# A change to a kernel

A Trainium2 kernel in Tile. Each change is traced through the code before it is run; then its result is given, and at the end why.

## The inputs

From the reference program:

~~~python
D_MODEL = 1024
BATCH = 1
SEQ = 1024
DEPTH = 2
CTX_LEN = 256
GRID_W = 64
N_EVEN = (DEPTH + 1) // 2
N_ODD = DEPTH // 2
NORM_EPS = 1e-6
F32 = jnp.float32
LRU_WIDTH = D_MODEL
LRU_HEADS = 8
LRU_HEAD_DIM = LRU_WIDTH // LRU_HEADS
LRU_CONV = 4
LRU_C = 8.0
S5_WIDTH = D_MODEL // 2
S5_GROUP = 16
S5_GROUPS = S5_WIDTH // S5_GROUP
S5_STATE = 64
S5_DT_MIN = 1e-3
S5_DT_MAX = 1e-1
EVEN_SPLITS = (LRU_WIDTH, 2 * LRU_WIDTH, 2 * LRU_WIDTH + S5_WIDTH)
EVEN_IN = 2 * LRU_WIDTH + 2 * S5_WIDTH
EVEN_MIX = LRU_WIDTH + S5_WIDTH
MLA_HEADS = 8
MLA_Q_RANK = 384
MLA_KV_RANK = 256
MLA_NOPE = 128
MLA_ROPE = 64
MLA_V = 128
MLA_WIDTH = MLA_HEADS * MLA_V
MLA_SPLITS = (MLA_Q_RANK, MLA_Q_RANK + MLA_KV_RANK, MLA_Q_RANK + MLA_KV_RANK + MLA_ROPE)
MLA_IN = MLA_Q_RANK + MLA_KV_RANK + MLA_ROPE + MLA_WIDTH
MLA_SCALE = 1.0 / math.sqrt(MLA_NOPE + MLA_ROPE)
ROPE_AXIS = MLA_ROPE // 2
ROPE_BASE = 10000.0
Q_BLOCK = 128
kernel_name = 'hybrid_rglru_s5_mla_prefix_dit'
~~~

The reference program's inputs, by name, type and shape:

~~~text
x: float32 [1, 1024, 1024]
c: float32 [1, 1024]
ctx: float32 [1, 256, 1024]
c_ctx: float32 [1024]
norm_g: float32 [2, 1024]
mod_w: float32 [2, 1024, 3072]
mod_b: float32 [2, 3072]
ev_w_in: float32 [1, 1024, 3072]
lru_conv_w: float32 [1, 4, 1024]
lru_conv_b: float32 [1, 1024]
lru_wr: float32 [1, 2, 8, 128, 128]
lru_br: float32 [1, 2, 1024]
lru_wi: float32 [1, 2, 8, 128, 128]
lru_bi: float32 [1, 2, 1024]
lru_lam: float32 [1, 2, 1024]
s5_lam_re: float32 [1, 2, 32, 64]
s5_lam_im: float32 [1, 2, 32, 64]
s5_log_dt: float32 [1, 2, 32, 64]
s5_b_re: float32 [1, 2, 32, 64, 16]
s5_b_im: float32 [1, 2, 32, 64, 16]
s5_c_re: float32 [1, 2, 32, 16, 64]
s5_c_im: float32 [1, 2, 32, 16, 64]
s5_d: float32 [1, 32, 16]
s5_glu_w: float32 [1, 512, 512]
s5_glu_b: float32 [1, 512]
ev_w_out: float32 [1, 1536, 1024]
mla_w_in: float32 [1, 1024, 1728]
mla_q_norm: float32 [1, 384]
mla_w_uq: float32 [1, 384, 1536]
mla_kv_norm: float32 [1, 256]
mla_w_ukv: float32 [1, 256, 2048]
mla_w_out: float32 [1, 1024, 1024]
final_g: float32 [1024]
~~~

## The kernel

This version passes the check below. Parts that the changes do not touch are left out, as marked.

~~~python
import math
from contextlib import ExitStack
import numpy as np
import concourse.bass as bass
import concourse.tile as tile
from concourse import mybir
F32 = mybir.dt.float32
F32R = mybir.dt.float32r
AF = mybir.ActivationFunctionType
ALU = mybir.AluOpType
PSUM = bass.MemoryType.PSUM
DRAM = bass.MemoryType.DRAM
NCTX, NLAT, NT = 256, 1024, 1280
BLK = ((0, 256), (256, 512), (768, 512))
SEG = ((0, 256, 1), (256, 1024, 0))
CH, NCH = 8, 160
EXT = NCH + 32
MAGIC = 1.5 * 2.0 ** 23
TWO_PI = float(np.float32(6.283185))
ONE_PI = TWO_PI / 2
INV_2PI = 1.0 / (2.0 * math.pi)
C1 = 6.28125
C2 = float(np.float32(np.round((2 * math.pi - C1) * 2 ** 21) / 2 ** 21))
C3 = 2 * math.pi - C1 - C2
EPS = 1e-6
SCALE = 1.0 / math.sqrt(192.0)
def shape_constants():
# ... lines 28 to 36 left out
    c = np.arange(NCH)[None, :]
    tau = np.where(d == 0, c, np.where(c < 32, 31 - c, 191 - c)).astype(np.float32)
    dmask = np.zeros((4, 2, 16, 16), np.float32)
    dmask[:, 0] = np.eye(16)
    inv = np.float32(10000.0) ** (-np.arange(0, 32, 2, dtype=np.float32) / np.float32(32))
    t = np.arange(NLAT)
    row = (t // 64).astype(np.float32)[:, None] * inv
    col = (t % 64).astype(np.float32)[:, None] * inv
    cosr, sinr = [], []
    for a in (row, col):
        cosr += [np.cos(a).T, np.cos(a).T]
        sinr += [-np.sin(a).T, np.sin(a).T]
    cosr, sinr = np.concatenate(cosr, 0), np.concatenate(sinr, 0)
    rope = np.stack([np.concatenate([cosr, cosr], 0), np.concatenate([sinr, sinr], 0)], 1)
    return {
# ... lines 52 to 57 stand in the diff
            lru_wi, lru_bi, lru_lam, s5_lam_re, s5_lam_im, s5_log_dt, s5_b_re, s5_b_im, s5_c_re, s5_c_im,
            s5_d, s5_glu_w, s5_glu_b, ev_w_out, mla_w_in, mla_q_norm, mla_w_uq, mla_kv_norm, mla_w_ukv,
            mla_w_out, final_g):
    def chan(a):
        return a.reshape(*a.shape[:-1], -1, 128)
    def wtiles(w, n=128):
        k, m = w.shape
        return w.reshape(k // 128, 128, m // n, n).transpose(2, 1, 0, 3)
    def states(a):
        return a[0].transpose(0, 2, 1).reshape(128, 32)
    out = {}
    out["xT"] = np.concatenate([ctx[0], x[0]], 0).T.reshape(8, 128, NT)
# ... lines 70 to 76 left out
    out["w_in"] = wtiles(ev_w_in[0])
    out["lru"] = np.concatenate([
# ... lines 79 to 82 left out
    out["gate_w"] = np.stack([lru_wr[0], lru_wi[0]], 1).reshape(4, 8, 128, 128).transpose(1, 2, 0, 3)
# ... lines 84 to 104 left out
class Kernel:
    def __init__(self, ctx, tc, t):
        self.tc, self.nc, self.t = tc, tc.nc, t
        self.const = ctx.enter_context(tc.tile_pool(name="const", bufs=1))
        self.dram = ctx.enter_context(tc.tile_pool(name="dram", bufs=1, space=DRAM))
        self.n = 0
        self.last = self.extra = None
        self.vk = "g", 3
    def pool(self, name, side="left"):
        return self.tc.alloc_tile_pool(name=name, bufs=1, side=side, reuse_waits="tile")
    def tl(self, pool, shape, tag, bufs, dtype=F32):
        self.n += 1
        return pool.tile(shape, dtype, name=f"{tag}_{self.n}", tag=tag, bufs=bufs)
    def big(self, shape=(128, NT), dtype=F32, name="b"):
        self.n += 1
        return self.slots.tile(list(shape), dtype, name=f"{name}_{self.n}", tag="big", bufs=11)
    def far(self, shape=(128, NT), dtype=F32, name="f"):
        self.n += 1
        return self.rslots.tile(list(shape), dtype, name=f"{name}_{self.n}", tag="far", bufs=16)
    def more(self, shape=(128, NT), dtype=F32, name="m"):
        if self.extra is None:
            return self.big(shape, dtype, name)
        self.n += 1
        return self.extra.tile(list(shape), dtype, name=f"{name}_{self.n}", tag="more", bufs=7)
    def bslot(self, shape=(128, NT), dtype=F32, name="s"):
        self.n += 1
        return self.bp.tile(list(shape), dtype, name=f"{name}_{self.n}", tag="b", bufs=8)
    def bank(self, shape, tag, bufs):
        n = math.prod(shape[1:])
        p = self.tl(self.ps, [128, 512], tag, bufs)[:, 0:n]
        if len(shape) == 2:
            return p
        names = "abc"[:len(shape) - 1]
        return p.rearrange(f"p ({' '.join(names)}) -> p {' '.join(names)}", **dict(zip(names, shape[1:])))
    def split(self, raw, pool, tag, bufs, shape):
        nc = self.nc
        self.n += 1
        hi = pool.tile(shape, F32R, name=f"{tag}_hi_{self.n}", tag=tag + "h", bufs=bufs)
        nc.scalar.copy(hi, raw)
        lo = pool.tile(shape, F32R, name=f"{tag}_lo_{self.n}", tag=tag + "l", bufs=bufs)
        nc.vector.tensor_sub(lo, raw, hi.bitcast(F32))
        return hi, lo
    def weights(self, src, k, n=128):
        return self.weight_parts(self.raw_weights(src, k, n))
    def raw_weights(self, src, k, n=128):
        self.n += 1
        raw = self.wp.tile([128, k, n], F32, name=f"wraw_{self.n}", tag="wraw", bufs=1)
        self.nc.sync.dma_start(raw, src)
        return raw
    def weight_parts(self, raw):
        return self.split(raw, self.wp, "w", 2, list(raw.shape))
# ... lines 156 to 159 left out
    def mm3(self, out, w, x, start, stop):
        mm = self.nc.tensor.matmul
        mm(out, w[0], x[0], start=start, stop=False)
        mm(out, w[0], x[1], start=False, stop=False)
        mm(out, w[1], x[0], start=False, stop=stop)
    def table(self, *a, **k):
        if self.last is None:
            self.last = self.nc.scalar.activation(*a, **k)
        else:
            with self.tc.issue_after(self.last.ins):
                self.last = self.nc.scalar.activation(*a, **k)
# ... lines 171 to 176 left out
    def set_const(self):
# ... lines 178 to 182 left out
        self.half_pi = c.tile([128, 1], F32, name="half_pi")
# ... lines 184 to 192 left out
    def mod_load(self, runs, alloc):
        nc, t = self.nc, self.t
        tiles = []
        for j in range(4):
            m = alloc([128, 2, 512], name="mw")
            c0 = 0
            for layer, part, k0, nk in runs:
                a = part * 1024 + 128 * k0
                nc.sync.dma_start(m[:, :, c0:c0 + 128 * nk],
                                  t["mod_w"][layer, 256 * j:256 * j + 256, a:a + 128 * nk].rearrange("(a p) c -> p a c", a=2))
                c0 += 128 * nk
            tiles.append(m)
        return tiles
    def mod_unit(self, runs, tiles, alloc, tag="s5", bufs=2):
        nc = self.nc
        pm = self.bank([128, 512], tag, bufs)
        for kt in range(8):
            g = 32 * (kt % 4)
            nc.tensor.matmul(pm[g:g + 32, :], self.cs[:, kt, :], tiles[kt // 2][:, kt % 2], start=(kt < 4), stop=(kt >= 4))
        row = alloc([128, 512], name="mrow")
        nc.vector.tensor_copy(row, pm)
        pt = self.bank([128, 4, 2], tag, bufs)
        for cc in range(4):
            nc.tensor.matmul(pt[:, cc], row[:, 128 * cc:128 * cc + 128], self.sel, start=True, stop=True)
        c0 = 0
        for layer, part, k0, nk in runs:
            for i in range(2):
                nc.vector.tensor_add(self.mod[layer, part][:, i, k0:k0 + nk], pt[:, c0:c0 + nk, i],
                                     self.mod_b[:, layer, part, k0:k0 + nk])
            c0 += nk
# ... lines 223 to 229 left out
        for ps, s, z in banks:
            nc.scalar.activation(r[:, s:s + z], ps, AF.Ln, bias=self.eps, scale=1.0 / n)
        for ps, s, z in banks:
# ... lines 233 to 239 left out
    def column_sums(self, acc, n=NT, tag="g", bufs=3):
        blocks = BLK if n == NT else [(s, min(512, n - s)) for s in range(0, n, 512)]
        banks = []
# ... lines 243 to 247 left out
    def token_rstd(self, acc, n, chans, tag="g", bufs=3):
        nc = self.nc
        nb = n // 128
        ps = self.bank([128, nb], tag, bufs)
# ... lines 252 to 254 left out
    def rstd_of(self, ps, chans):
# ... lines 256 to 259 left out
        nc.scalar.activation(e, ps, AF.Sqrt, bias=self.eps, scale=1.0 / chans)
# ... lines 261 to 266 left out
        hi, lo = (parts[:, i, 0:nb] for i in range(2))
# ... lines 268 to 270 left out
    def spread(self, rstd, tag="g", bufs=3):
        parts, n = rstd
        banks = []
# ... lines 274 to 282 left out
    def s5_small(self):
        nc, t, c, sp = self.nc, self.t, self.const, self.sp
        tt, ts, stt = nc.vector.tensor_tensor, nc.vector.tensor_scalar, nc.vector.scalar_tensor_tensor
# ... lines 286 to 288 left out
        self.s5_rho = c.tile([128, 32], F32, name="s5rho")
        self.s5_u8 = c.tile([128, 32], F32, name="s5u8")
# ... lines 291 to 299 left out
        NP = 19
        v = sp.tile([128, 32, NP], F32, name="s5v", tag="vx", bufs=4)
        w = sp.tile([128, 32, NP], F32, name="s5w", tag="vx", bufs=4)
        bc = lambda a, k: a.unsqueeze(2).to_broadcast([128, 32, k])
# ... lines 304 to 310 left out
        sn = sp.tile([128, 32, NP], F32, name="s5sin")
        hs = sp.tile([128, 32, NP], F32, name="s5half")
        nc.scalar.activation(sn, v, AF.Sin, scale=TWO_PI)
        nc.scalar.activation(hs, v, AF.Sin, scale=ONE_PI)
# ... lines 315 to 342 left out
        for k, b in enumerate((b_r, b_i)):
            nc.sync.dma_start(b, t["s5bc"][:, k])
        f_r, f_i = bc(fr, 16), bc(fi, 16)
        for k, (p, q, op) in enumerate(((b_r, b_i, ALU.subtract), (b_i, b_r, ALU.add))):
# ... lines 347 to 351 left out
    def s5_weights(self, Pre, Pim, bb, ccp):
        nc, sp = self.nc, self.sp
        tt, stt = nc.vector.tensor_tensor, nc.vector.scalar_tensor_tensor
        scr = self.s5scr = self.dram.tile([16, 128, 4, 2, 128], F32, name="s5scr")
        seq = self.s5seq = self.dram.tile([32, 16, 256], F32, name="s5seq")
        vx = lambda *shape: self.tl(sp, [128, *shape], "vx", 4)
        b4 = lambda a, m: a.unsqueeze(2).to_broadcast([128, 4, m, 16])
        p4 = lambda a: a.unsqueeze(3).to_broadcast([128, 4, a.shape[2], 16])
        for Q in range(8):
            gs = slice(4 * Q, 4 * Q + 4)
            if Q % 4 == 0:
                Kt = self.tl(sp, [128, 4, 144], "s5K", 1)
                pads = []
                for k in range(2):
                    p = self.tl(sp, [128, 16, 32], "pad", 2)
                    nc.gpsimd.memset(p, 0.0)
                    hg = slice(4 * Q, 4 * Q + 16)
                    nc.vector.tensor_copy(p[0:64, :, 0:16], bb[0:64, k, hg])
                    nc.vector.tensor_copy(p[64:128, :, 16:32], bb[64:128, k, hg])
                    pads.append(p)
            for k in range(2):
                V, x = vx(4, 8, 16), vx(4, 8, 16)
                pr, pi = p4(Pre[:, gs, 0:8]), p4(Pim[:, gs, 0:8])
                tt(V, pr, b4(bb[:, k, gs], 8), ALU.mult)
                nc.gpsimd.tensor_tensor(x, pi, b4(bb[:, 1 - k, gs], 8), ALU.mult)
                tt(V, V, x, ALU.subtract if k == 0 else ALU.add)
                pt = self.bank([128, 4, 128], "s5", 2)
                for g in range(4):
                    nc.tensor.transpose(pt[:, g], V[:, g].rearrange("p j h -> p (j h)"), self.ident)
                st = self.tl(sp, [128, 4, 128], "st", 2)
# ... lines 382 to 387 stand in the diff
                pr, pi = p4(Pre[:, gs, 8:17]), p4(Pim[:, gs, 8:17])
                tt(C, pr, b4(ccp[:, k, gs], 9), ALU.mult)
                nc.gpsimd.tensor_tensor(x, pi, b4(ccp[:, 1 - k, gs], 9), ALU.mult)
                if k == 0:
                    tt(C, C, x, ALU.subtract)
                else:
                    stt(C, C, -1.0, x, ALU.mult, ALU.subtract)
                for b in range(2):
# ... lines 396 to 401 stand in the diff
                o = pk[32 * g4:32 * g4 + 32]
                for k in range(2):
                    C = Cs[k][:, g4].rearrange("p m h -> p (m h)")
                    nc.tensor.matmul(o[:, 16:144], pads[k][:, g % 16], C[:, 16:144], start=(k == 0), stop=(k == 1))
                for k in range(2):
                    both = bb[:, k, g:g + 2].rearrange("p g h -> p (g h)")
                    nc.tensor.matmul(o[:, 0:16], both, Cs[k][:, g4, 0], start=(k == 0), stop=(k == 1))
            nc.scalar.copy(Kt[:, Q % 4], pk)
            stt(Kt[:, Q % 4, 0:16], self.dmask, self.s5d[:, Q:Q + 1], Kt[:, Q % 4, 0:16], ALU.mult, ALU.add)
            if Q % 4 == 3:
                dst = seq[4 * Q - 12:4 * Q + 4].rearrange("(q g) h n -> g h q n", g=4)
# ... lines 413 to 416 left out
            yield
    def start(self, outs):
        nc, t = self.nc, self.t
        mp = self.pool("mod0")
        mw = lambda shape, name: self.tl(mp, shape, name, 8)
        unit = lambda part, u: ((0, part, 4 * u, 4),)
        xt, xp, self.n0 = [], [], []
        def load_x(n):
            for kt in range(len(xt), len(xt) + n):
                x = self.big([128, NT], name="xT")
                nc.sync.dma_start(x, t["xT"][kt])
                xt.append(x)
        def raw(nt, alloc=None):
            if not alloc:
                return self.raw_weights(t["w_in"][nt], 8)
            r = alloc([128, 8, 128], name="wraw")
            nc.sync.dma_start(r, t["w_in"][nt])
            return r
        def products(w, p, src, kt):
            for b, (s, z) in enumerate(BLK):
                self.mm3(p[b], (w[0][:, kt], w[1][:, kt]), tuple(a[:, s:s + z] for a in src[kt]), kt == 0, kt == 7)
        def pair(ws, src):
            ps = [[], []]
            for i in range(10):
                for n, tag in enumerate(("mm", "g")):
# ... lines 442 to 447 left out
        def x_parts(kt):
            x = xt[kt]
            hi, lo = self.far(dtype=F32R, name="xhi"), self.far(dtype=F32R, name="xlo")
# ... lines 451 to 464 left out
        def n_parts(kt):
            x = xt[kt]
            hi, lo = self.far(dtype=F32R, name="n0hi"), self.far(dtype=F32R, name="n0lo")
# ... lines 468 to 479 left out
        def shifted(w, o, dst):
# ... lines 481 to 483 left out
            bias = self.tl(self.const, [128, 2], "bias0", 2)
# ... lines 485 to 489 left out
        with self.tc.manual_schedule():
# ... lines 491 to 493 left out
            raws = [raw(16)]
# ... lines 495 to 506 left out
            ws = [self.weight_parts(raws[0])]
            acc = self.big([128, NT], name="acc0")
            run = pair(ws, xp)
            for kt in range(8):
# ... lines 511 to 517 left out
                if kt < 7:
                    ps = next(run)
# ... lines 520 to 525 left out
            next(run)
            rs = self.big([128, NT], name="rs0")
            for p, s, z in self.spread(rstd, "s5", 2):
                nc.scalar.copy(rs[:, s:s + z], p)
            next(run)
            o = [scaled(ps[0])]
            parts = self.const.tile([128, 2, 8, 2], F32R, name="shparts")
            for u in range(2):
                self.mod_unit(unit(0, u), m[2 + u], self.row)
            o.append(scaled(ps[1]))
            shT = sh.rearrange("p i k -> p k i")
            nc.scalar.copy(parts[:, 0], shT)
# ... lines 538 to 540 left out
            next(run)
            shifted(ws[0], o[0], outs[0])
            w2[1] = self.weight_parts(raw19)
            raws = [raw(0)]
            next(run)
            shifted(ws[1], o[1], outs[1])
            w3 = [self.weight_parts(raws[0]), None]
            raws.append(raw(1))
            normed(0)
            for i in range(8):
                ps = next(run)
                if i == 5:
                    o = [scaled(ps[0])]
                    shifted(w2[0], o[0], outs[2])
                if i == 7:
                    o.append(scaled(ps[1]))
                    shifted(w2[1], o[1], outs[3])
                    w3[1] = self.weight_parts(raws[1])
                else:
                    normed(i + 1)
                n_parts(i)
            mp.release()
            self.gp = self.pool("gw")
            self.sp = self.pool("setup")
# ... lines 565 to 577 stand in the diff
        ws = [self.weights(self.t["w_in"][nt], 8) for nt in nts]
        ps = [[self.bank([128, z], tag, 3) for _, z in BLK] for tag, _ in zip(("mm", "g"), nts)]
        def part(w, p, b, kt):
            s, z = BLK[b]
            self.mm3(p[b], (w[0][:, kt], w[1][:, kt]), tuple(a[:, s:s + z] for a in self.n0[kt]), kt == 0, kt == 7)
        if len(nts) == 1:
            for b in range(3):
                for kt in range(8):
                    part(ws[0], ps[0], b, kt)
        else:
            for kt in range(8):
                for w, p in zip(ws, ps):
                    for b in range(3):
                        part(w, p, b, kt)
        for evac, p in zip(evacs, ps):
            for b, (s, z) in enumerate(BLK):
                evac(p[b], s, z)
        return ps
    def fill(self, n=1):
        for _ in range(n):
            if self.fillers:
                self.raw_in(*self.fillers.pop(0))
    def raw_in(self, nt, out):
        nc = self.nc
        self.w_in((nt,), (self.raw_evac(out),))
    def raw_evac(self, out):
        def evac(p, s, z):
            o = self.row((128, z))
            self.nc.scalar.copy(o, p)
            self.nc.sync.dma_start(out[:, s:s + z], o)
        return evac
    def lru_prep(self):
        nc = self.nc
        lam = self.lru[:, :, 5:7]
        sp = self.big([128, 4, 8, 2], name="lrusp")
        e, s, s2, q = (sp[:, i] for i in range(4))
        tt, ts, stt = nc.vector.tensor_tensor, nc.vector.tensor_scalar, nc.vector.scalar_tensor_tensor
        nc.scalar.activation(e, lam, AF.Abs)
        nc.scalar.activation(e, e, AF.Exp, scale=-1.0)
        ts(s, e, 2.0, None, ALU.add)
        nc.vector.reciprocal(s, s)
        tt(s, s, e, ALU.mult)
        tt(s2, s, s, ALU.mult)
        ts(q, s2, 1.0 / 17, 1.0 / 15, ALU.mult, ALU.add)
        for k in (13, 11, 9, 7, 5, 3, 1):
            tt(q, q, s2, ALU.mult)
            ts(q, q, 1.0 / k, None, ALU.add)
        tt(q, q, s, ALU.mult)
        ts(e, lam, -1.0, 0.0, ALU.mult, ALU.max)
        stt(q, q, 2.0, e, ALU.mult, ALU.add)
# ... lines 628 to 761 stand in the diff
        for i in range(4):
            y = self.big(name="yg")
            nc.sync.dma_start(y, self.ydr[128 * i:128 * i + 128].rearrange("p j c -> p (j c)"))
            nc.scalar.activation(y, y, AF.Gelu_apprx_tanh)
            ys.append((y, *self.split_big(y, alloc=self.bslot if i < 3 else self.big)))
    def s5_glu(self):
        nc = self.nc
        by_chunk = lambda a: a.rearrange("p (c j) -> p j c", j=CH)
        ys, gbs = self.ys, []
        for i in range(4):
            gb = self.big(name="gb")
            nc.sync.dma_start(gb, self.gbdr[128 * i:128 * i + 128])
            nc.scalar.activation(gb, gb, AF.Silu)
            gbs.append(by_chunk(gb))
        for i in range(4):
            w = self.weights(self.t["glu_w"][i], 4)
            g = self.big(name="glu")
            for s, z in BLK:
                p = self.bank([128, z], "g", 3)
                for kt in range(4):
                    self.mm3(p, (w[0][:, kt], w[1][:, kt]), (ys[kt][1][:, s:s + z], ys[kt][2][:, s:s + z]), kt == 0, kt == 3)
                nc.scalar.activation(g[:, s:s + z], p, AF.Sigmoid, bias=self.gains[:, 29 + i:30 + i])
            nc.vector.tensor_mul(g, g, ys[i][0])
            nc.vector.tensor_mul(gbs[i], g.rearrange("p (j c) -> p j c", j=CH), gbs[i])
            self.mix[8 + i] = self.split_big(gbs[i].rearrange("p j c -> p c j").rearrange("p c j -> p (c j)"), alloc=self.bslot if i < 3 else self.big)
    def mix_a(self, h):
        nc = self.nc
        m, g = self.big(name="mixa"), self.big(name="ga")
        nc.sync.dma_start(m, self.mixdr[h])
        nc.sync.dma_start(g, self.gadr[h])
        nc.scalar.activation(g, g, AF.Silu)
        nc.vector.tensor_mul(m, m, g)
        self.mix[h] = self.split_big(m, alloc=self.far)
    def split_big(self, m, width=NT, alloc=None):
        nc, alloc = self.nc, alloc or self.big
        hi = alloc([128, width], F32R, name="hi")
        nc.scalar.copy(hi, m)
# ... lines 799 to 805 stand in the diff
        self.gbdr = dr("gbdr", [512, NT])
        self.mixdr, self.gadr, self.x1dr = (dr(n, [8, 128, NT]) for n in ("mixdr", "gadr", "x1dr"))
        self.rp = self.pool("rows")
        self.slots = self.pool("L")
# ... lines 810 to 843 stand in the diff
        self.s5_act()
        self.fill(len(self.fillers) - 2)
        last = [self.fillers.pop(0) for _ in range(2)]
        evs = [self.raw_evac(o) for _, o in last]
        self.w_in([nt for nt, _ in last], evs)
        for h in range(8):
            self.mix_a(h)
        self.s5_glu()
        self.out0()
    def out0(self):
# ... lines 854 to 856 left out
        acc = self.bslot([128, NT], name="acc1")
        for dt in range(8):
            ws = [self.weights(self.t["w_out"][dt, :, 6 * i:6 * i + 6], 6) for i in range(2)]
            xr = self.big([128, NT], name="xr")
            nc.sync.dma_start(xr, self.t["xT"][dt])
            ps = [self.bank([128, z], "g" if dt % 2 else "mm", 3) for _, z in BLK]
            for n, w in enumerate(ws):
                for p, (s, z) in zip(ps, BLK):
                    for k in range(6):
                        x = self.mix[6 * n + k]
                        self.mm3(p, (w[0][:, k], w[1][:, k]), tuple(a[:, s:s + z] for a in x), n + k == 0, n * k == 5)
            for p, (s, z), i in zip(ps, BLK, (1, 0, 0)):
                nc.vector.scalar_tensor_tensor(xr[:, s:s + z], p, gt[:, i, dt:dt + 1], xr[:, s:s + z], ALU.mult, ALU.add)
# ... lines 870 to 872 left out
            elif dt == 7:
# ... lines 874 to 876 left out
            else:
                sq = self.big([128, NT], name="sq1")
                nc.scalar.activation(sq, xr, AF.Square)
                nc.vector.tensor_add(acc, acc, sq)
            if dt < 6:
                self.mod_unit(runs[dt], self.mod_load(runs[dt], self.big), self.row)
# ... lines 883 to 888 left out
    def norm1(self):
# ... lines 890 to 892 left out
        for dt in range(8):
            al = self.far if dt < 6 else self.big
            hi = al([128, NT + 2], F32R, name="n1hi")
            lo = al([128, NT + 2], F32R, name="n1lo")
# ... lines 897 to 906 left out
    def proj1(self, nt, lat, spread=False, alloc=None):
# ... lines 908 to 911 left out
        bias = self.wp.tile([128, 2], F32, name=f"bias{nt}", tag="bias", bufs=4)
# ... lines 913 to 917 left out
        ps = [self.bank([128, z], "mm", 3) for _, z in blocks]
# ... lines 919 to 922 left out
        for b, kt in order:
# ... lines 924 to 926 left out
        for p, (s, z) in zip(ps, blocks):
            if s <= 256 < s + z:
                nc.vector.tensor_copy(bias, p[:, 256 - s:258 - s])
            for a, b in ((s, min(s + z, 256)), (max(s, 258), s + z)):
                if a < b:
                    t0 = a - (2 if a >= 258 else 0)
                    nc.vector.tensor_mul(o[:, t0 - off:t0 - off + b - a], p[:, a - s:b - s], self.rstd1[:, t0:t0 + b - a])
        return o, bias
    def low_rank(self, nts, lat, alloc=None):
# ... lines 936 to 939 left out
        for m, nt in enumerate(nts):
            o, bias = self.proj1(nt, lat, alloc=alloc)
# ... lines 942 to 973 left out
    def layer1(self):
# ... lines 975 to 978 left out
        kr, bias = self.proj1(0, False, True)
# ... lines 980 to 997 left out
    def gate1(self, h):
        g, bias = self.proj1(6 + h, True)
        self.nc.scalar.activation(g, g, AF.Silu, bias=bias[:, 1:2])
        self.nc.gpsimd.dma_start(self.gdr[h], g)
    def queries(self):
# ... lines 1003 to 1010 left out
        for j in range(0, 12, 2):
            w = self.weights(self.t["w_uq"][j // 2], 6)
            for i in range(2):
                nt = Q_ORDER[j + i]
# ... lines 1015 to 1037 left out
    def load_q(self, h):
        nc = self.nc
        halves = [slice(c, c + NLAT // 2) for c in (0, NLAT // 2)]
        raw = self.qraw()
# ... lines 1042 to 1046 left out
        yield [lambda e=e: part(e) for e in halves]
# ... lines 1048 to 1056 left out
        yield [lambda e=e: part_r(e) for e in halves]
# ... lines 1058 to 1061 left out
        return sg, self.big([128, NLAT], name="oh")
# ... lines 1063 to 1084 left out
    def attention(self):
# ... lines 1086 to 1090 left out
        mm = nc.tensor.matmul
        def products(u, e, d, s, z):
            h, p_ = u
            k, q, qr, _, _ = st[h]
            hb = 64 * (h % 2)
            c0 = 256 * p_ + 128 * e
# ... lines 1097 to 1102 left out
        class Unit:
            def __init__(x, u):
                x.u = u
                x.sm = [self.tl(self.at2, [128, 12], "sm", 6) for _ in range(2)]
                x.S = [[None] * 3 for _ in range(2)]
                x.P = [None] * 2
                x.hi, x.lo, x.pt = [None] * 5, [None] * 5, [None] * 5
                x.pv, x.left = None, 30
# ... lines 1111 to 1113 left out
            def C(x):
                c = self.bank([128, 2, 256], "Sc", 1)
                for e in range(2):
                    x.S[e][0] = c[:, e]
                    products(x.u, e, x.S[e][0], 0, 256)
            def T(x, e, n):
                nc.vector.reduce_max(x.sm[e][:, n:n + 1], x.S[e][n], axis=mybir.AxisListType.X)
            def E(x, e):
                sm = x.sm[e]
                nc.vector.reduce_max(sm[:, 3:4], sm[:, 0:3], axis=mybir.AxisListType.X)
                nc.vector.tensor_scalar(sm[:, 4:5], sm[:, 3:4], -SCALE, None, ALU.mult)
                x.P[e] = self.bslot(name="P") if e and x.u[0] else self.big(name="P")
                for n, (s, z) in enumerate(BLK):
                    nc.scalar.activation(x.P[e][:, s:s + z], x.S[e][n], AF.Exp, bias=sm[:, 4:5], scale=SCALE,
                                         accum_out=sm[:, 5 + n:6 + n])
            def N(x, e):
                sm = x.sm[e]
                nc.vector.reduce_sum(sm[:, 8:9], sm[:, 5:8], axis=mybir.AxisListType.X)
                nc.vector.reciprocal(sm[:, 9:10], sm[:, 8:9])
                nc.vector.tensor_scalar(x.P[e], x.P[e], sm[:, 9:10], None, ALU.mult)
# ... lines 1134 to 1143 left out
            def R(x, t):
                nc.vector.tensor_sub(x.lo[t], x.pt[t], x.hi[t].bitcast(F32))
# ... lines 1146 to 1151 left out
            def W(x, t):
                for i in range(2):
                    for v in vs[x.u[0] // 2][2 * t + i]:
                        x.weigh(v, x.hi[t][:, i])
            def V(x, t):
                for i in range(2):
                    x.weigh(vs[x.u[0] // 2][2 * t + i][0], x.lo[t][:, i])
# ... lines 1159 to 1165 left out
        turn = [(w[0], tuple(map(int, w[1:-1])), int(w[-1])) for w in
                "R42 L020 C0 X0 T000 V32 L010 T020 F11 T010 F01 W42 R11 E00 R01 L120 V42 L110 Z2 F21 W11 V11 T100 T120 T110 "
                "F31 W01 W21 E10 R21 R31 V01 V21 N00 N10 X0 F41 Y0 W31 Y0".split()]
# ... lines 1169 to 1174 left out
            def split(n):
                w[n] = self.weight_parts(raw.pop(n))
# ... lines 1177 to 1223 left out
        raws = {}
# ... lines 1225 to 1294 left out
        (r, _, _), = self.spread(rstd, "pv", 1)
# ... lines 1296 to 1301 left out
        half, parts = slice(0, 512), (slice(0, 256), slice(256, 512))
        raws = {}
# ... lines 1304 to 1335 left out
    def release(self):
        self.at2.release()
        self.at1.release()
        self.bp.release()
        self.slots.release()
        self.rp.release()
        self.wp.release()
def program(tc, t, upto=None):
    with ExitStack() as ctx:
        k = Kernel(ctx, tc, t)
        for phase in ((k.layer0, k.layer1), (k.attention, k.release)):
            with tc.tile_pool(name="ps", bufs=1, space=PSUM, reuse_waits="tile") as k.ps:
# ... lines 1348 to 1360 left out
~~~

## The check

Each version is built for the chip and then run in the instruction-level simulator with its race detector on. The run must end, and the outputs must be finite and agree with the reference within bounds. A version can fail by a data race, a semaphore race, a deadlock, NaN or inf, wrong values, a read of memory that it has not written, or a refusal by the build. The simulator fills memory that was never written with NaN and refuses most reads of bytes that still belong to an earlier tile. Tile gives a tile its slot at its first write; tiles of one tag take their slots in the order in which the code first writes them, while other ready work may be reordered; a deadlock over slots is found when the kernel is built.

## Change 1, to the kernel above

~~~diff
--- before.py
+++ after.py
@@ -52,6 +52,17 @@
         "ident": ident, "sel": np.tile(np.eye(32, 2, dtype=np.float32), (4, 1)), "kpow": kpow, "tau": tau,
         "dmask": dmask.reshape(128, 16), "rope": rope.astype(np.float32),
     }
+BATCH_TURNS = (2, 2, 2, 3, 3, 3, 4, 4, 4, 5, 5, 6, 6, 6, 7, 7)
+TURN0 = ("U00 U10 W0 V00 G000 P0 E0 V10 G010 P0 E0 E0 G100 U0- U1- P0 W0 E0 E0 G110 P0 A00 A10 M00 E0 E0 P0 H00 H10 M10 E0 E0 "
+         "E0 V0- Q00 Q10 P0 W0 E0 E0 B00 E0 E0 V1- D00 E0 N00 E0 E0")
+TURN1 = ("G000 U0- U1- P0 B11 D11 E0 N11 G010 P0 E0 E0 Y1 G100 P0 W0 E0 E0 G110 P0 C0- C1- C2- A00 A10 M00 E0 E0 P0 I- H00 H10 M10 E0 E0 "
+         "E0 V0- Q00 Q10 P0 W0 E0 E0 B00 E0 E0 V1- D00 E0 N00 E0 E0")
+TURN = ("G000 U0- U1- k00 P0 B11 D11 N11 o21 l10 a00 G010 P0 s00 Y1 W0 G100 r00 k10 P0 d00 M00 G110 P0 o00 l20 a10 A00 A10 C0- s10 C1- C2- r10 k20 P0 "
+        "d10 I- V0- H00 H10 M10 o10 l0- a20 P0 s20 Q00 Q10 W0 V1- B00 r20 D00 N00 t0- d20 t1- t2-")
+TURN2 = "l00 t00 " + TURN.replace("P0", "P0 t10", 1).replace("G010", "t20 G010", 1)
+TURN7 = TURN.replace("U0- U1-", "R0").replace("C0-", "R0").replace("C2-", "R0").replace("I-", "R0")
+TURN8 = "B11 D11 N11 o21 Y1"
+TURNS = (TURN0, TURN1, TURN2, TURN, TURN, TURN, TURN, TURN7, TURN8)
 Q_ORDER = (8, 0, 1, 9, 2, 3, 10, 4, 5, 11, 6, 7)
 ROPE_ORDER = np.concatenate([np.arange(0, 16), np.arange(32, 48), np.arange(16, 32), np.arange(48, 64)])
 def lay_out(x, c, ctx, c_ctx, norm_g, mod_w, mod_b, ev_w_in, lru_conv_w, lru_conv_b, lru_wr, lru_br,
@@ -382,6 +393,7 @@
                 nc.scalar.copy(st, pt)
                 nc.gpsimd.dma_start(scr[2 * Q:2 * Q + 2, :, k].rearrange("b p g n -> p b g n"),
                                     st.rearrange("p (b g) n -> p b g n", b=2))
+                yield
             Cs = []
             for k in range(2):
                 C, x = vx(4, 9, 16), vx(4, 9, 16)
@@ -396,6 +408,7 @@
                     nc.sync.dma_start(scr[2 * Q + b, :, 2 + k],
                                       C[:, 2 * b:2 * b + 2, 1:9].rearrange("p g m h -> p g (m h)"))
                 Cs.append(C)
+            yield
             pk = self.bank([128, 144], "s5", 2)
             for g4 in range(4):
                 g = 4 * Q + g4
@@ -565,13 +578,13 @@
             self.lru_prep()
             small = self.s5_small()
             run = pair(w3, self.n0)
-            us = {}
+            self.xa, self.us = {}, {}
             for i in range(10):
                 ps = next(run)
                 if i == 7:
-                    us[0] = self.convolve(0, ps[0])
-            us[1] = self.convolve(1, ps[1])
-        return us, self.s5_weights(*small)
+                    self.convolve(0, ps[0])
+            self.convolve(1, ps[1])
+        return self.s5_weights(*small)
     def row(self, shape=(128, 512), name="row"):
         return self.tl(self.rp, list(shape), "row", 2)
     def w_in(self, nts, evacs=()):
@@ -628,134 +641,226 @@
         self.lru_s = self.const.tile([128, 2, 8, 2], F32, name="lrus")
         ts(self.lru_s[:, 0], q, -8.0, None, ALU.mult)
         ts(self.lru_s[:, 1], q, 4.0, None, ALU.mult)
+    def conv_in(self, h, p, b):
+        s, z = BLK[b]
+        if b == 0:
+            self.xa[h], self.us[h] = self.big(name="xa"), [self.big(name="u")]
+        self.nc.scalar.copy(self.xa[h][:, s:s + z], p)
+        self.nc.scalar.activation(self.us[h][0][:, s:s + z], p, AF.Identity, bias=self.lru[:, h, 4:5], scale=self.lru[:, h, 2:3])
+    def conv_tap(self, h, i):
+        k, d = ((0, -2), (1, -1), (3, 1))[i]
+        x, u = self.xa[h], self.us[h][0]
+        for s, z, _ in SEG:
+            a, b = s + max(0, -d), s + z - max(0, d)
+            self.nc.vector.scalar_tensor_tensor(u[:, a:b], x[:, a + d:b + d], self.lru[:, h, k:k + 1], u[:, a:b], ALU.mult, ALU.add)
+    def conv_parts(self, h):
+        del self.xa[h]
+        self.us[h] += self.split_big(self.us[h][0])
     def convolve(self, h, banks):
-        nc = self.nc
-        x = self.big([128, NT], name="xa")
-        u = self.big([128, NT], name="u")
-        cw = lambda k: self.lru[:, h, k:k + 1]
-        for p, (s, z) in zip(banks, BLK):
-            nc.scalar.copy(x[:, s:s + z], p)
-            nc.scalar.activation(u[:, s:s + z], p, AF.Identity, bias=cw(4), scale=cw(2))
-        stt = nc.vector.scalar_tensor_tensor
-        for s, z, _ in SEG:
-            for k, d in ((0, -2), (1, -1), (3, 1)):
-                a, b = s + max(0, -d), s + z - max(0, d)
-                stt(u[:, a:b], x[:, a + d:b + d], cw(k), u[:, a:b], ALU.mult, ALU.add)
-        return u, self.split_big(u)
-    def head_in(self, h):
-        return self.convolve(h, self.w_in((h,))[0])
-    def head_mix(self, h, u, us):
-        nc = self.nc
-        stt, scan = nc.vector.scalar_tensor_tensor, nc.vector.tensor_tensor_scan
-        ri = []
-        for d in range(2):
-            raw = self.tl(self.gp, [128, 2, 128], "gwraw", 2)
-            nc.sync.dma_start(raw, self.t["gate_w"][h, :, 2 * d:2 * d + 2])
-            gw = self.split(raw, self.gp, "gw", 2, [128, 2, 128])
-            slot = self.more if d else self.big
-            r, i = slot(name="r"), slot(name="i")
-            for q, o in ((0, r), (1, i)):
+        for b, p in enumerate(banks):
+            self.conv_in(h, p, b)
+        for i in range(3):
+            self.conv_tap(h, i)
+        self.conv_parts(h)
+    def s5t(self, shape, tag, bufs=1):
+        return self.tl(self.sp, shape, tag, bufs)
+    def recurrences(self, steps):
+        nc = self.nc
+        stt, scan, tt, ts = (nc.vector.scalar_tensor_tensor, nc.vector.tensor_tensor_scan, nc.vector.tensor_tensor,
+                             nc.vector.tensor_scalar)
+        rv = lambda v, s, z: v[:, s:s + z][:, ::-1]
+        class Head:
+            def __init__(x, h):
+                x.h, x.r, x.i, x.a, x.raw, x.gw = h, {}, {}, {}, {}, {}
+            def U(x, d):
+                x.raw[d] = self.tl(self.gp, [128, 2, 128], "gwraw", 2)
+                nc.sync.dma_start(x.raw[d], self.t["gate_w"][x.h, :, 2 * d:2 * d + 2])
+            def V(x, d):
+                x.gw[d] = self.split(x.raw.pop(d), self.gp, "gw", 2, [128, 2, 128])
+            def G(x, d, q):
+                o = (x.i if q else x.r)[d] = self.big(name="ri"[q])
+                hi, lo = self.us[x.h][1:]
                 for s, z in BLK:
                     p = self.bank([128, z], "g", 3)
-                    self.mm3(p, (gw[0][:, q], gw[1][:, q]), tuple(a[:, s:s + z] for a in us), True, True)
+                    self.mm3(p, (x.gw[d][0][:, q], x.gw[d][1][:, q]), (hi[:, s:s + z], lo[:, s:s + z]), True, True)
                     k = 7 + 2 * d + q
-                    self.table(o[:, s:s + z], p, AF.Sigmoid, bias=self.lru[:, h, k:k + 1])
-            ri.append((r, i))
-        ab = []
-        for d in range(2):
-            a = self.more(name="a")
-            self.table(a, ri[d][0], AF.Exp, scale=self.lru_s[:, 0, h, d:d + 1])
-            ab.append(a)
-        for d in range(2):
-            self.table(ri[d][0], ri[d][0], AF.Tanh, scale=self.lru_s[:, 1, h, d:d + 1])
-        for d in range(2):
-            self.table(ri[d][0], ri[d][0], AF.Sqrt)
-        hs = []
-        for d in range(2):
-            (r, i), a = ri[d], ab[d]
-            nc.gpsimd.tensor_mul(i, i, u)
-            stt(i, a, 1.0, i, ALU.add, ALU.mult)
-            nc.vector.tensor_mul(i, i, r)
-            if d == 0:
-                scan(r, a, i, 0.0, ALU.mult, ALU.add)
-            else:
-                rv = lambda v, s, z: v[:, s:s + z][:, ::-1]
-                scan(rv(r, 0, NCTX), rv(a, 0, NCTX), rv(i, 0, NCTX), 0.0, ALU.mult, ALU.add)
-                scan(rv(r, NCTX, NLAT), rv(a, NCTX, NLAT), rv(i, NCTX, NLAT), r[:, 0:1], ALU.mult, ALU.add)
-            hs.append(r)
-        nc.gpsimd.tensor_add(hs[0], hs[0], hs[1])
-        nc.gpsimd.dma_start(self.mixdr[h], hs[0])
-    def s5t(self, shape, tag, bufs=1):
-        return self.tl(self.sp, shape, tag, bufs)
-    def s5_tables(self, b):
-        nc = self.nc
-        tt, ts = nc.vector.tensor_tensor, nc.vector.tensor_scalar
-        v = self.s5t([128, 2, NCH], "y")
-        cos = self.s5t([128, 2, NCH], "cos", 2)
-        sn = self.s5t([128, 2, 2, NCH], "sin", 2)
-        gs = slice(2 * b, 2 * b + 2)
-        tt(v, self.s5_u8[:, gs].unsqueeze(2).to_broadcast([128, 2, NCH]),
-           self.tau.unsqueeze(1).to_broadcast([128, 2, NCH]), ALU.mult)
-        ts(cos, v, MAGIC, -MAGIC, ALU.add, ALU.add)
-        tt(v, v, cos, ALU.subtract)
-        nc.scalar.activation(cos, v, AF.Abs)
-        self.table(sn[:, 0], v, AF.Sin, scale=TWO_PI)
-        self.table(cos, cos, AF.Sin, scale=-TWO_PI, bias=self.half_pi)
-        nc.gpsimd.tensor_scalar(sn[:, 1], sn[:, 0], -1.0, None, ALU.mult)
-        return cos, sn
-    def s5_batch(self, b, cos, sn):
-        nc = self.nc
-        tt, scan = nc.vector.tensor_tensor, nc.vector.tensor_tensor_scan
-        w = self.s5t([128, 5, 2, 128], "s5wt", 2)
-        nc.sync.dma_start(w[:, 0:4], self.s5scr[b])
-        for g in range(2):
-            a = self.s5seq[2 * b + g]
-            nc.sync.dma_start(w[:, 4, g], bass.AP(a.tensor, a.offset + 16, [[16, 8], [256, 16], [1, 128]]))
-        U = self.s5t([128, 2, NCH], "U", 2)
-        for g in range(2):
-            c0 = (2 * b + g) * 16
-            nc.sync.dma_start(U[:, g], self.udr[c0:c0 + 16].rearrange("h j c -> j h c"))
-        t2 = self.s5t([128, 2, 2, NCH], "t2")
-        rho, G = self.s5t([128, 2, EXT], "rho"), self.s5t([128, 2, 2, EXT], "G")
-        S = G[:, :, :, 0:NCH]
-        H = self.s5t([128, 4 * EXT + 2], "H")
-        half = self.s5_rho[:, 2 * b:2 * b + 2].unsqueeze(2).to_broadcast([128, 2, EXT])
-        nc.gpsimd.tensor_tensor(rho, half, half, ALU.add)
-        nc.gpsimd.memset(rho[0:64, :, 0:1], 0.0)
-        nc.gpsimd.memset(rho[64:128, :, EXT - 1:EXT], 0.0)
-        for g in range(2):
-            p = self.bank([128, 2, NCH], "s5", 2)
-            for k in range(2):
-                nc.tensor.matmul(p[:, k], w[:, k, g], U[:, g], start=True, stop=True)
-            tt(t2[:, :, g], sn[:, :, g], p[:, ::-1], ALU.mult)
-            tt(S[:, :, g], p, cos[:, g].unsqueeze(1).to_broadcast([128, 2, NCH]), ALU.mult)
-        tt(S, S, t2, ALU.add)
-        nc.gpsimd.tensor_copy(G[:, :, :, NCH:EXT], G[:, :, :, 0:32])
-        fl = lambda a: a.rearrange("p g c -> p (g c)")
-        n = 2 * EXT
-        for k in range(2):
-            a = n * k
-            scan(H[0:64, 2 + a:2 + a + n], fl(rho)[0:64], fl(G[:, k])[0:64], 0.0, ALU.mult, ALU.add)
-            scan(H[64:128, a:a + n][:, ::-1], fl(rho)[64:128][:, ::-1], fl(G[:, k])[64:128][:, ::-1], 0.0, ALU.mult, ALU.add)
-        Hv = H[:, 1:1 + 4 * EXT].rearrange("p (k g c) -> p k g c", k=2, g=2)
-        nc.gpsimd.memset(Hv[0:64, :, :, 0:1], 0.0)
-        nc.gpsimd.memset(Hv[64:128, :, :, EXT - 1:EXT], 0.0)
-        nc.gpsimd.tensor_copy(Hv[64:128, :, :, 0:32], Hv[64:128, :, :, NCH:EXT])
-        Hn = Hv[:, :, :, 0:NCH]
-        tt(t2, sn[:, ::-1], Hn[:, ::-1], ALU.mult)
-        R = S
-        tt(R, Hn, cos.unsqueeze(1).to_broadcast([128, 2, 2, NCH]), ALU.mult)
-        tt(R, R, t2, ALU.add)
-        p = self.bank([128, 2, NCH], "s5", 2)
-        for g in range(2):
-            nc.tensor.matmul(p[:, g], w[:, 4, g], U[:, g], start=True, stop=False)
-            nc.tensor.matmul(p[:, g], w[:, 2, g], R[:, 0, g], start=False, stop=False)
-            nc.tensor.matmul(p[:, g], w[:, 3, g], R[:, 1, g], start=False, stop=True)
-        y = self.s5t([128, 2, NCH], "y")
-        nc.scalar.copy(y, p)
-        for g in range(2):
-            c0 = (2 * b + g) * 16
-            nc.sync.dma_start(self.ydr[c0:c0 + 16].rearrange("h j c -> j h c"), y[:, g])
+                    nc.scalar.activation(o[:, s:s + z], p, AF.Sigmoid, bias=self.lru[:, x.h, k:k + 1])
+            def A(x, d):
+                x.a[d] = self.big(name="a")
+                nc.scalar.activation(x.a[d], x.r[d], AF.Exp, scale=self.lru_s[:, 0, x.h, d:d + 1])
+            def H(x, d):
+                nc.scalar.activation(x.r[d], x.r[d], AF.Tanh, scale=self.lru_s[:, 1, x.h, d:d + 1])
+            def Q(x, d):
+                nc.scalar.activation(x.r[d], x.r[d], AF.Sqrt)
+            def M(x, d):
+                nc.gpsimd.tensor_mul(x.i[d], x.i[d], self.us[x.h][0])
+            def B(x, d):
+                stt(x.i[d], x.a[d], 1.0, x.i[d], ALU.add, ALU.mult)
+            def D(x, d):
+                nc.vector.tensor_mul(x.i[d], x.i[d], x.r[d])
+            def N(x, d):
+                r, a, i = x.r[d], x.a[d], x.i[d]
+                if d == 0:
+                    scan(r, a, i, 0.0, ALU.mult, ALU.add)
+                else:
+                    scan(rv(r, 0, NCTX), rv(a, 0, NCTX), rv(i, 0, NCTX), 0.0, ALU.mult, ALU.add)
+                    scan(rv(r, NCTX, NLAT), rv(a, NCTX, NLAT), rv(i, NCTX, NLAT), r[:, 0:1], ALU.mult, ALU.add)
+            def Y(x):
+                nc.gpsimd.tensor_add(x.r[0], x.r[0], x.r[1])
+                nc.gpsimd.dma_start(self.mixdr[x.h], x.r[0])
+            def C(x, i):
+                self.conv_tap(x.h, i)
+            def I(x):
+                self.conv_parts(x.h)
+        class Batch:
+            def __init__(x, b):
+                x.b = b
+            def t(x):
+                v = self.s5t([128, 2, NCH], "y")
+                x.cos = self.s5t([128, 2, NCH], "cos", 4)
+                x.sin = self.s5t([128, 2, NCH], "sin", 4)
+                gs = slice(2 * x.b, 2 * x.b + 2)
+                tt(v, self.s5_u8[:, gs].unsqueeze(2).to_broadcast([128, 2, NCH]),
+                   self.tau.unsqueeze(1).to_broadcast([128, 2, NCH]), ALU.mult)
+                ts(x.cos, v, MAGIC, -MAGIC, ALU.add, ALU.add)
+                tt(x.sin, v, x.cos, ALU.subtract)
+                nc.scalar.activation(x.cos, x.sin, AF.Abs)
+                nc.scalar.activation(x.sin, x.sin, AF.Sin, scale=TWO_PI)
+                nc.scalar.activation(x.cos, x.cos, AF.Sin, scale=-TWO_PI, bias=self.half_pi)
+            def l(x):
+                w = x.w = self.s5t([128, 5, 2, 128], "s5wt", 2)
+                nc.sync.dma_start(w[:, 0:4], self.s5scr[x.b])
+                for g in range(2):
+                    a = self.s5seq[2 * x.b + g]
+                    nc.sync.dma_start(w[:, 4, g], bass.AP(a.tensor, a.offset + 16, [[16, 8], [256, 16], [1, 128]]))
+                x.U = self.s5t([128, 2, NCH], "U", 2)
+                for g in range(2):
+                    c0 = (2 * x.b + g) * 16
+                    nc.sync.dma_start(x.U[:, g], self.udr[c0:c0 + 16].rearrange("h j c -> j h c"))
+            def k(x):
+                x.rho = self.s5t([128, 2, EXT], "rho")
+                half = self.s5_rho[:, 2 * x.b:2 * x.b + 2].unsqueeze(2).to_broadcast([128, 2, EXT])
+                nc.gpsimd.tensor_tensor(x.rho, half, half, ALU.add)
+                nc.gpsimd.memset(x.rho[0:64, :, 0:1], 0.0)
+                nc.gpsimd.memset(x.rho[64:128, :, EXT - 1:EXT], 0.0)
+            def a(x):
+                x.p = [self.bank([128, 2, NCH], "s5", 2) for _ in range(2)]
+                for g in range(2):
+                    for k in range(2):
+                        nc.tensor.matmul(x.p[g][:, k], x.w[:, k, g], x.U[:, g], start=True, stop=True)
+            def s(x):
+                x.t2 = self.s5t([128, 2, 2, NCH], "t2")
+                x.G = self.s5t([128, 2, 2, EXT], "G")
+                S = x.G[:, :, :, 0:NCH]
+                for g in range(2):
+                    tt(x.t2[:, :, g], x.sin[:, g].unsqueeze(1).to_broadcast([128, 2, NCH]), x.p[g][:, ::-1], ALU.mult)
+                    tt(S[:, :, g], x.p[g], x.cos[:, g].unsqueeze(1).to_broadcast([128, 2, NCH]), ALU.mult)
+                tt(S[:, 0], S[:, 0], x.t2[:, 0], ALU.add)
+                tt(S[:, 1], S[:, 1], x.t2[:, 1], ALU.subtract)
+                nc.gpsimd.tensor_copy(x.G[:, :, :, NCH:EXT], x.G[:, :, :, 0:32])
+            def r(x):
+                H = self.s5t([128, 4 * EXT + 2], "H")
+                fl = lambda a: a.rearrange("p g c -> p (g c)")
+                n = 2 * EXT
+                for k in range(2):
+                    a = n * k
+                    scan(H[0:64, 2 + a:2 + a + n], fl(x.rho)[0:64], fl(x.G[:, k])[0:64], 0.0, ALU.mult, ALU.add)
+                    scan(H[64:128, a:a + n][:, ::-1], fl(x.rho)[64:128][:, ::-1], fl(x.G[:, k])[64:128][:, ::-1], 0.0, ALU.mult, ALU.add)
+                Hv = H[:, 1:1 + 4 * EXT].rearrange("p (k g c) -> p k g c", k=2, g=2)
+                nc.gpsimd.memset(Hv[0:64, :, :, 0:1], 0.0)
+                nc.gpsimd.memset(Hv[64:128, :, :, EXT - 1:EXT], 0.0)
+                nc.gpsimd.tensor_copy(Hv[64:128, :, :, 0:32], Hv[64:128, :, :, NCH:EXT])
+                x.H = Hv[:, :, :, 0:NCH]
+            def d(x):
+                bc = lambda a: a.unsqueeze(1).to_broadcast([128, 2, 2, NCH])
+                tt(x.t2, bc(x.sin), x.H[:, ::-1], ALU.mult)
+                R = x.R = x.G[:, :, :, 0:NCH]
+                tt(R, x.H, bc(x.cos), ALU.mult)
+                tt(R[:, 0], R[:, 0], x.t2[:, 0], ALU.subtract)
+                tt(R[:, 1], R[:, 1], x.t2[:, 1], ALU.add)
+            def o(x):
+                p = self.bank([128, 2, NCH], "s5", 2)
+                for g in range(2):
+                    nc.tensor.matmul(p[:, g], x.w[:, 4, g], x.U[:, g], start=True, stop=False)
+                    nc.tensor.matmul(p[:, g], x.w[:, 2, g], x.R[:, 0, g], start=False, stop=False)
+                    nc.tensor.matmul(p[:, g], x.w[:, 3, g], x.R[:, 1, g], start=False, stop=True)
+                y = self.s5t([128, 2, NCH], "y")
+                nc.scalar.copy(y, p)
+                for g in range(2):
+                    c0 = (2 * x.b + g) * 16
+                    nc.scalar.dma_start(self.ydr[c0:c0 + 16].rearrange("h j c -> j h c"), y[:, g])
+        gates = [(20 + i, self.gbdr[128 * i:128 * i + 128]) for i in range(4)] + [(8 + h, self.gadr[h]) for h in range(8)]
+        tiles = []
+        for n in range(8):
+            tiles += [(n + 1, None)] if 0 < n < 7 else [gates.pop(0)]
+            tiles.append(gates.pop(0))
+        self.fillers = gates
+        raws, ws = [], []
+        def load_tile():
+            if load_tile.n < len(tiles):
+                raws.append(self.raw_weights(self.t["w_in"][tiles[load_tile.n][0]], 8))
+                load_tile.n += 1
+        load_tile.n = 0
+        class Tiles:
+            n = b = 0
+            def W(x):
+                if raws:
+                    ws.append(self.weight_parts(raws.pop(0)))
+                    load_tile()
+            def P(x):
+                if x.n == len(tiles):
+                    return
+                nt, out = tiles[x.n]
+                s, z = BLK[x.b]
+                p = self.bank([128, z], "mm", 3)
+                w = ws[0]
+                for kt in range(8):
+                    self.mm3(p, (w[0][:, kt], w[1][:, kt]), tuple(a[:, s:s + z] for a in self.n0[kt]), kt == 0, kt == 7)
+                if out is None:
+                    self.conv_in(nt, p, x.b)
+                else:
+                    o = self.row((128, z))
+                    nc.scalar.copy(o, p)
+                    nc.scalar.dma_start(out[:, s:s + z], o)
+                x.b = (x.b + 1) % 3
+                if x.b == 0:
+                    x.n += 1
+                    ws.pop(0)
+            def E(x):
+                next(steps, None)
+            def R(x):
+                if x.mods:
+                    x.mods.pop(0)()
+        heads = [Head(h) for h in range(8)]
+        batches = [Batch(b) for b in range(16)]
+        of_turn = {}
+        for b in batches:
+            of_turn.setdefault(BATCH_TURNS[b.b], []).append(b)
+        stream = Tiles()
+        stream.mods = []
+        for u in range(2):
+            r = ((0, 2, 4 * u, 4),)
+            ld = []
+            stream.mods += [lambda r=r, ld=ld: ld.extend(self.mod_load(r, self.big)),
+                            lambda r=r, ld=ld: self.mod_unit(r, ld, self.row)]
+        with self.tc.manual_schedule():
+            load_tile()
+            for n, turn in enumerate(TURNS):
+                if n == 2:
+                    self.sp.release()
+                    self.sp = self.pool("sp")
+                for w in turn.split():
+                    k, a, age = w[0], tuple(map(int, w[1:-1])), -1 if w[-1] == "-" else int(w[-1])
+                    if k in "WPER":
+                        getattr(stream, k)()
+                    elif k.islower():
+                        bs = of_turn.get(n - age, [])
+                        if a[0] < len(bs):
+                            getattr(bs[a[0]], k)()
+                    else:
+                        h = n - age
+                        if (2 if k in "CI" else 0) <= h < 8:
+                            getattr(heads[h], k)(*a)
     def s5_act(self):
         nc = self.nc
         self.ys = ys = []
@@ -799,7 +904,7 @@
         lo = alloc([128, width], F32R, name="lo")
         nc.vector.tensor_sub(lo, m, hi.bitcast(F32))
         return hi, lo
-    def layer0(self):
+    def layer0(self, upto=False):
         nc, tc = self.nc, self.tc
         dr = lambda name, shape: self.dram.tile(shape, F32, name=name)
         self.udr, self.ydr = (dr(n, [512, CH, NCH]) for n in ("udr", "ydr"))
@@ -810,34 +915,11 @@
         self.wp = self.pool("wp", "right")
         self.rslots = self.pool("n0", "right")
         urows = lambda d, i: d[128 * i:128 * i + 128]
-        us, step = self.start([urows(self.udr, i) for i in range(4)])
-        gbs = [(20 + i, urows(self.gbdr, i)) for i in range(4)]
-        gas = [(8 + h, self.gadr[h]) for h in range(8)]
-        self.fillers = gbs + gas
+        steps = self.start([urows(self.udr, i) for i in range(4)])
         self.mix = [None] * 12
-        b = 0
-        for h in range(8):
-            self.head_mix(h, *us.pop(h))
-            if h + 2 < 8:
-                us[h + 2] = self.head_in(h + 2)
-            if h < 2:
-                r = ((0, 2, 4 * h, 4),)
-                self.mod_unit(r, self.mod_load(r, self.big), self.row)
-            if h < 3:
-                for _ in range(2 if h else 4):
-                    next(step)
-            if h == 2:
-                self.sp.release()
-                self.sp = self.pool("sp")
-                tabs = [self.s5_tables(b) for b in range(2)]
-            if h > 2:
-                for b in range(3 * h - 9, 3 * h - 6):
-                    self.s5_batch(b, *tabs[b])
-                    if b < 14:
-                        tabs.append(self.s5_tables(b + 2))
-                self.fill()
-        self.fill()
-        self.s5_batch(15, *tabs[15])
+        self.recurrences(steps)
+        if upto:
+            return
         self.sp.release()
         self.gp.release()
         self.bp = self.pool("B")
~~~

### Trace

1. The diff, hunk by hunk.
- Turn strings: `BATCH_TURNS`, `TURN0`, `TURN1`, `TURN2`, `TURN`, `TURN7`, `TURN8`; nine turns in `TURNS`.
- `s5_weights`: two more `yield` lines (one inside the first `k` loop, one after `Cs`).
- `start`: `self.xa`, `self.us` replace `us`; only the generator is returned.
- Convolution cut into `conv_in`, `conv_tap`, `conv_parts`: tag "big", 11 slots.
- `recurrences`: classes `Head`, `Batch`, `Tiles`. Tags big, gwraw, gw, cos and sin (4), y, s5wt, U, rho, t2, G, H, row, wraw, w; PSUM tags g (3), mm (3), s5 (2). All inside `self.tc.manual_schedule()`.
- `layer0`: calls `recurrences(steps)`; an `upto` parameter.

2. Generator trips. Each Q now yields 2 + 1 + 1 = 4 times, so 8 Q need 32 calls. `E0` occurs 17 times in `TURN0` and 17 times in `TURN1`, 34 in all; `next(steps, None)` absorbs the surplus. `s5scr` and `s5seq` are therefore fully written before `self.sp.release()` at n == 2 and before the first `l00`.

3. Tiles. `tiles` has two entries per turn: two gates in turn 0, `(n + 1, None)` plus a gate in turns 1 to 6, two gates in turn 7. That uses 10 of 12 gates. `self.fillers` keeps 2, so `fill(len(self.fillers) - 2)` does nothing and the two pops succeed. Every turn 0 to 7 has six `P0`. In `TURN` the first `W0` falls after the second P, so `ws` holds two entries, which the 2 buffers of "w" allow; the third P pops the older.

4. Do the heads get their inputs? Turn n runs tile `(n+1, None)` in its first three P, and `C0-` comes after the fourth P, so `self.xa[n+1]` is complete. `I-` then makes hi and lo before `G000` of turn n+1. `V0-` and `V1-` come after `G110`, so the two gw slots are free. The taps and the range 2 <= h < 8 match heads 2 to 7; heads 0 and 1 come from `convolve`.

5. S5 arithmetic. Formerly `sn[:, 1]` held minus sin. Now k=0 adds `t2` and k=1 subtracts it in `s`, while `d` does the opposite. That equals the old signs. Every batch gets t, l, k, a, s, r, d, o: turns 5 and 7 have two batches, and `a[0] < len(bs)` skips index 2.

6. Single-buffered S5 tags in a middle turn. `G`: o21 precedes s00, o00 precedes s10, o10 precedes s20. `H`: d00 precedes r10, d10 precedes r20. `rho`: r00 precedes k10. `t2`: d00 precedes s10. `s5wt` holds {previous 2, 0}, then {0,1}, {1,2}, {2, next 0}: never three. `cos` peaks at 3 of 4. No slot here waits on a later word.

7. Big slots, turn n. At the start: head n's u, hi, lo and head n-1's r0, r1, i1, a1, that is 7. `G000` 8, conv_in 10, N11 brings 8, `G010` 9, Y1 brings 7, then `G100` and `G110` 9, hi and lo go, 7, `A00 A10` 9, `I-` 10. Within 11. Turn 7 has no convolution but loads four `mw` tiles at the first R: 8 + 4 = 12. The fourth waits for i1 or a1 of head 6, freed by N11. Only the sync queue waits there, and B11, D11, N11 need nothing from that queue behind it, so it resolves. Later `A10` reaches 7 + 4 = 11 exactly.

8. PSUM tag "s5", 2 slots, in `TURN`. `o21` takes one and its ACT copy frees it; `a00` takes both; `s00` frees them; `o00`, `a10`, `s10`, `o10`, `a20`, `s20` likewise alternate. Is anything placed between an `a` and its `s` that wants a third? In turns 2 to 6 the words between are G, A, P, C, Q kinds, on tags g, mm, or none.

9. In turn 7 the question has another answer. `TURN7` replaces "C0-" with `R0`, giving "o00 l20 a10 A00 A10 R0 s10 C1- R0 r10". R calls in turn 7: the first (at "U0- U1-") is `mod_load`; the second, at this place, is `self.mod_unit(r, ld, self.row)`. Its defaults are `tag="s5", bufs=2`. `BATCH_TURNS` gives turn 7 batches 14 and 15, so `a10` is real: `x.p = [self.bank([128, 2, NCH], "s5", 2) for _ in range(2)]` with matmuls into both. Both s5 slots belong to batch 15 until `s10` reads them.

10. Following the second R. `pm` needs an s5 slot at its first matmul. A slot becomes free only when the DVE lines of `s10`, `tt(x.t2[:, :, g], ..., x.p[g][:, ::-1], ALU.mult)` and `tt(S[:, :, g], x.p[g], ...)`, are done. But `mod_unit` has `nc.vector.tensor_copy(row, pm)`, written before those lines and on the same engine. The copy waits for the matmul into `pm`, the matmul waits for the release of `x.p[0]`, and that release waits for `s10`, behind the copy. The Trainium skill's PSUM page says the VectorE queue is strict FIFO, so nothing on the chip lets `s10` pass.

11. Could the builder move `s10` ahead? Outside a manual schedule, ready work may be reordered, and `s10` depends on nothing in `mod_unit`. Here the whole loop stands in `with self.tc.manual_schedule():`. The change also drops `self.table`, whose `issue_after` fixed the order of the activations issued through it, in favour of plain `nc.scalar.activation`, and encodes order word by word in the turn strings. Both only make sense if the written order per engine is kept. The definition of `manual_schedule` is not printed, which leaves some doubt.

12. Remaining R words. The third is a load: four bigs after the first four would be freed, at 11. The fourth, in place of "I-", comes after `s10` and `d10`, and turn 7 has no `a20`; its s5 banks are free. Only the second R stands inside a held pair.

13. Weighing. Names, counts, signs and the other slots close. The one place that does not is the second R of turn 7: three live s5 tiles on two slots, with the freeing reads behind a DVE copy that needs the third. With written order kept, the cycle is certain and is found when the kernel is built. The forecast is a deadlock; the remaining chance is that the builder lets the `s10` lines go first.

Verdict before the run: it deadlocks (chance of passing: 35 in 100).

### Result

The version deadlocked.

~~~text
DeadlockException: Deadlock detected!
Tile wraw_847_5245 (needed by I-5246, InstDMACopy from kernel.py::163) is waiting for a slot of tag 'wraw' of pool 'wp' (bufs=1); all of that tag's slots are held by wraw_797_4979.
Tile w_hi_798_4981 (needed by I-4982, InstTensorCopy from kernel.py::154) is waiting for a slot of tag 'wh' of pool 'wp' (bufs=2); all of that tag's slots are held by w_hi_743_4663, w_hi_796_4975.
Tile s5_764_4793 (needed by I-4794, InstMatmult from kernel.py::222) is waiting for a slot of tag 's5' of pool 'ps' (bufs=2); all of that tag's slots are held by s5_760_4783, s5_761_4784.
Tile mw_769_4820 (needed by I-4821, InstDMACopy from kernel.py::212) is waiting for a slot of tag 'big' of pool 'L' (bufs=11); all of that tag's slots are held by a_762_4789, a_763_4791, i_735_4608, i_752_4728, mw_722_4540, mw_723_4542, mw_724_4544, mw_725_4546, r_718_4524, r_744_4667, u_654_4136.
If the tiles on a line above must be live at the same time, raise bufs= for their tag or give some of them another tag.
  line 1439, in kernel: with tile.TileContext(nc) as tc:
~~~

## Trying a fix

Steps 9 and 10 found it: s5_764_4793, needed by the matmul at kernel.py::222, is `pm`; s5_760_4783 and s5_761_4784 are batch 15's pair. The mw, w_hi and wraw lines follow from that stall. The repair tried here puts turn 7's first `mod_unit` after `s10`.

~~~diff
--- before.py
+++ after.py
@@ -61,5 +61,5 @@
         "d10 I- V0- H00 H10 M10 o10 l0- a20 P0 s20 Q00 Q10 W0 V1- B00 r20 D00 N00 t0- d20 t1- t2-")
 TURN2 = "l00 t00 " + TURN.replace("P0", "P0 t10", 1).replace("G010", "t20 G010", 1)
-TURN7 = TURN.replace("U0- U1-", "R0").replace("C0-", "R0").replace("C2-", "R0").replace("I-", "R0")
+TURN7 = TURN.replace("U0- U1-", "R0").replace("C0- s10", "s10 R0").replace("C2-", "R0").replace("I-", "R0")
 TURN8 = "B11 D11 N11 o21 Y1"
 TURNS = (TURN0, TURN1, TURN2, TURN, TURN, TURN, TURN, TURN7, TURN8)
~~~

With `s10 R0`, the reads that free both s5 banks precede `mod_unit`'s copy on VectorE, so `pm` and then `pt` get slots. The four R words keep their order. The second load then has seven tiles of head 7 plus four mw, exactly 11 big slots, once the first mw tiles are released. Later s5 uses in turn 7 hold no pair across a `mod_unit`. A race or wrong value that the build error hid is the main remaining risk, since nothing has run yet. Chance of passing: 83 in 100.

The patched version passed the check.

The pass confirms steps 9 and 10: with `s10` ahead of the first `mod_unit`, the stall and the other three waits are gone. The move is one repair and not a must: the message also offers another tag or more `bufs`. The patch cures the fault and keeps the four `R` words in order; it gives up only that unit's place before `s10`. The patched version was not run on a chip. The default `tag="s5", bufs=2` of `mod_unit` remains, so an `R` that runs `mod_unit` between the `a` and the `s` of a real batch would stall again; an `R` that runs `mod_load` takes no s5 bank.

## Why change 1 failed

The rule that decides: under `manual_schedule()`, if a tag's live tiles fill its slots, at least one slot must be freed by last uses that do not stand, on their engine, behind a line that waits, directly or through other lines, for the new tile. Its body is not printed; the message and the pass bear the rule out. Before the change, `s5_batch` took one s5 bank at a time and read it before the next. The loop in `layer0` ran `mod_unit` whole at `h < 2`, before the first `s5_batch`, so no batch's banks were held across it.

On a chip. The build stops while the instructions are being ordered, so no program exists and nothing reaches a chip.

The trace in hindsight. Steps 9 and 10 decided it, and the message and the passing run bear them out. Step 11 rested on the unprinted `manual_schedule`; the deadlock settles that doubt, since `s10` was not moved ahead. Step 8 is false where it lists "G, A, P, C, Q kinds": between an `a` and its `s` in `TURN` stand G and P, then A and C, then P; the Q words follow `s20`. It also leaves out the `t20` that `TURN2` puts between `a00` and `s00`, which takes no PSUM tag. Recounts hold: 17 + 17 `E0` against 32 yields, six `P0` in each of turns 0 to 7, and 7 + 4 = 11 bigs at `A10`. The patched version loads its second four mw tiles at that same total, and passes.

To carry over. When a helper that takes slots of a shared tag is inserted as a word in a hand-ordered schedule, count that tag's live tiles at that place. If they fill the slots, check whether the uses that free them stand, on their engine, behind a line that waits for the helper's new tile.
